# A change to a kernel

A Trainium2 kernel in raw Bass. Each change is traced through the code before it is run; then its result is given, and at the end why.

## The inputs

From the reference program:

~~~python
D_MODEL = 2048
BATCH = 1
SEQ = 256
DEPTH = 1
DEC_BATCH = 8
DEC_SEQ = 4
PAST_LEN = 1024
PAGE_SIZE = 128
D_MIX = D_MODEL
D_SSD = D_MIX // 2
SSD_HEAD_DIM = 64
SSD_HEADS = D_SSD // SSD_HEAD_DIM
SSD_GROUPS = 2
SSD_STATE = 128
SSD_CONV = 4
SSD_CHUNK = 128
CONV_DIM = D_SSD + 2 * SSD_GROUPS * SSD_STATE
D_ATT = D_MIX - D_SSD
ATT_HEAD_DIM = 128
ATT_HEADS = D_ATT // ATT_HEAD_DIM
Q_BLOCK = 128
SB_BIAS_INIT = -7.0
D_FF = 5632
FFN_CONV = 3
IN_DIM = D_SSD + CONV_DIM + SSD_HEADS + 3 * D_ATT
EPS = 1e-6
kernel_name = 'hybrid_ssd_stickbreak_convffn_step'
~~~

The reference program's inputs, by name, type and shape:

~~~text
x_prompt: float32 [1, 256, 2048]
x_sample: float32 [8, 4, 2048]
c_prompt: float32 [1, 2048]
c_sample: float32 [8, 2048]
cache_k: float32 [1, 80, 128, 8, 128]
cache_v: float32 [1, 80, 128, 8, 128]
page_table: int32 [8, 8]
state_ssm: float32 [1, 8, 16, 64, 128]
state_conv: float32 [1, 8, 3, 1536]
state_ffn_conv: float32 [1, 8, 2, 11264]
w_ada: float32 [1, 2048, 12288]
b_ada: float32 [1, 12288]
g_pre_mix: float32 [1, 2048]
g_post_mix: float32 [1, 2048]
g_pre_ffn: float32 [1, 2048]
g_post_ffn: float32 [1, 2048]
w_in: float32 [1, 2048, 5648]
conv_w: float32 [1, 4, 1536]
conv_b: float32 [1, 1536]
dt_bias: float32 [1, 16]
a_log: float32 [1, 16]
d_skip: float32 [1, 16]
g_ssd_norm: float32 [1, 1024]
sb_bias: float32 [1, 8]
w_out: float32 [1, 2048, 2048]
w_ffn_in: float32 [1, 2048, 11264]
ffn_conv_w: float32 [1, 3, 11264]
ffn_conv_b: float32 [1, 11264]
w_ffn_out: float32 [1, 5632, 2048]
~~~

## The kernel

This version passes the check below. Parts that the changes do not touch are left out, as marked.

~~~python
from contextlib import ExitStack
import concourse.bass as bass
from concourse import mybir
F32 = mybir.dt.float32
F32R = mybir.dt.float32r
I32 = mybir.dt.int32
ALU = mybir.AluOpType
ACT = mybir.ActivationFunctionType
ds = bass.ds
P = 128
SSD_CHUNK = 128
KCONV = 4
KFFN = 3
EPS = 1e-6
MC = 4
GC = MC * P
QC = 4
RING = 4
DEPTHS = (8, 7, 6, 5)
HIGH = 3
EXP_AND_LN = "natural_log_exp_and_others"
class Count:
    def __init__(self, eng, sem):
        self.eng, self.sem, self.base, self.n = eng, sem, 0, 0
    def mark(self, ins):
        self.n += 1
        ins.then_inc(self.sem, 1)
# ... lines 28 to 31 left out
    def link(self, ins):
        self.mark(ins)
        self.settle()
# ... lines 35 to 58 left out
def hybrid_step(nc, x_prompt, x_sample, c_prompt, c_sample, cache_k, cache_v, page_table, state_ssm, state_conv,
# ... lines 60 to 63 left out
    _, SEQ, DM = x_prompt.shape
    NB, LS, _ = x_sample.shape
    TS = NB * LS
    T = SEQ + TS
    NT = SEQ // P
    KC = DM // P
    _, _, HS, PD, NS = state_ssm.shape
    DSSD = HS * PD
    SC = DSSD // P
    CD = conv_w.shape[2]
    XC = CD // P
    G = (CD - DSSD) // (2 * NS)
    GCH = SC // G
    _, NPOOL, PAGE, HA, DH = cache_k.shape
    DATT = HA * DH
    AC = DATT // P
    NPG = page_table.shape[1]
    DFF = w_ffn_out.shape[1]
    FC = DFF // P
# ... lines 83 to 85 left out
    ZP, XP, QP, KP, VP = 0, SC, SC + XC, SC + XC + AC, SC + XC + 2 * AC
# ... lines 87 to 114 left out
    with ctx:
        BASE = -(-nc.sbuf_base // 32) * 32
        at = lambda name, shape, off, dt=F32: nc.alloc_sbuf_tensor_at(name, shape, dt, offset=BASE + off)
        CH = T * 4
        UNIT = QC * GC * 4
        WREG = RING * UNIT
# ... lines 121 to 138 left out
        ones = keep("ones", [P, P])
        incl = keep("incl", [P, P])
        later = keep("later", [P, P])
        cmask = keep("cmask", [P, 3 * P])
        sel = keep("sel", [HS, SC, P])
# ... lines 144 to 146 left out
        dtb, nega, dskip, eps = (small[0:n, i:i + 1] for i, n in enumerate((HS, HS, HS, P)))
        sbb, dskE = small[:, 4:4 + HA], small[:, 4 + HA:4 + HA + SC]
        fourth = small[:, 4 + HA + SC:]
        incl_s = keep("incl_s", [TS, TS])
        later_s = keep("later_s", [TS, TS])
# ... lines 152 to 156 left out
        dA_tok = keep("dA_tok", [P, NT + 1, HS])
        dt_tok = keep("dt_tok", [P, NT + 1, HS])
        dend_tok = keep("dend_tok", [P, NT + 2, HS])
        D = cur[0]
# ... lines 161 to 182 left out
        oT = at("oT", [P, AC, T], WREG + 8192)
# ... lines 184 to 191 left out
        cout = at("cout", [27 * 4, 3, P], WREG + 26624 + 1536)
        zrow = at("zrow", [P, 2, P], WREG + 17408)
        later_pages = at("later_pages", [P, NPG, HA, LS], WREG + 21504)
        qmask = at("qmask", [P, HA * (HQ + LS)], WREG + 22528)
        orow = at("orow", [P, 2, P], D + 32768)
        sp_new = at("sp_new", [TS, HA, TS], WREG + 30848)
        xc = at("xc", [P, XC, T], D)
# ... lines 199 to 227 stand in the diff
        yhi = at("yhi", [P, SC, T], D, F32R)
        ylo = at("ylo", [P, SC, T], D + SC * CH, F32R)
        mT = at("mT", [P, KC, T], D + 16 * CH)
        sq2 = at("sq2", [P, KC, T], D + 32 * CH)
# ... lines 232 to 257 left out
        ps = ctx.enter_context(nc.psum_tensor("ps", [P, 8, 512], F32))
# ... lines 259 to 277 left out
        z_full, z_e, z_sp, tail_full, w_e, w_ready, o_full, o_out = (
            sem(n) for n in ("z_full", "z_e", "z_sp", "tail_full", "w_e", "w_ready", "o_full", "o_out"))
# ... lines 280 to 283 left out
        zrow_out, z_T, dn_suffix, orow_out, o_T = (sem(n) for n in ("zrow_out", "z_T", "dn_suffix", "orow_out", "o_T"))
        qb_ready, page_scored, page_summed = sem("qb_ready"), sem("page_scored"), sem("page_summed")
        dn_na, dn_e, dn_sp, dtail_full, dn_d, dn_w, do_out = (
            sem(n) for n in ("dn_na", "dn_e", "dn_sp", "dtail_full", "dn_d", "dn_w", "do_out"))
        ov_hi, ov_lo = sem("ov_hi"), sem("ov_lo")
        conv_done, silu_done = sem("conv_done"), sem("silu_done")
        g2 = sem("g2")
        seg_full, steps_ready, dec_ready, sco_ready, yd_full, yd_out = (
            sem(n) for n in ("seg_full", "steps_ready", "dec_ready", "sco_ready", "yd_full", "yd_out"))
# ... lines 293 to 305 left out
        (dt_na, dt_act, dA_full, dA_ready, ac_full, ac_out, ac_exp, eaE_made,
         acE_full, xdt_full, xdt_out, B_full, bh_out, cbm_made, xde_made, yo_full, yo_out,
         z_silu, y_gated, ysq_ready, y_normed, f_add) = (
            sem(n) for n in ("dt_na", "dt_act", "dA_full", "dA_ready", "ac_full", "ac_out",
# ... lines 310 to 319 left out
        NPAGES = NB * NPG
# ... lines 321 to 378 left out
        PARTS = (slice(0, 2), slice(2, 4), slice(4, 8), slice(8, 12), slice(12, 16))
        block = ctx.enter_context(nc.Block())
        @block.sync
        def _(sp):
            pos = Place()
            def load(src):
                u = pos.u
                if ring.free[u]:
                    sp.wait_ge(w_used, ring.free[u])
                sp.dma_start(landed_at(u), src).then_inc(raw_full[ring.slot[u]], 16)
                pos.u += 1
            def rows(w, j, col):
# ... lines 391 to 404 left out
            sp.wait_ge(w_used, BEFORE_OUT)
            sp.wait_ge(in_misc, 16 * 6)
            for i, (kind, n) in enumerate(PAGE_ORDER):
                place = PAGE_PLACE[i]
                if place in PAGE_PLACE[:i]:
                    old, last = PAGE_ORDER[max(j for j in range(i) if PAGE_PLACE[j] == place)]
                    if old == "k":
                        sp.wait_ge(kT_full, 2 * (last + 1))
                    else:
                        sp.wait_ge(page_summed, last + 1)
                pg = sp.value_load(ptab[0:1, n:n + 1], min_val=0, max_val=NPOOL - 1)
# ... lines 416 to 422 stand in the diff
                    if kind == "a":
                        ada()
                    else:
                        q, g = product_of(pos.g)
                        load(rows(w_out_v, q, g * GC))
                        pos.g += 1
            for b in range(NB):
                if b == 2:
                    sp.wait_ge(silu_done, 1)
                    sp.wait_ge(dA_full, 1)
                    mixing(OUTPUT[:EARLY])
                if b >= 2:
                    sp.wait_ge(hn_out, b - 1)
                sp.dma_start(h0[:, b % 2], state_ssm[0, b].rearrange("(c a) d n -> (a d) c n", a=P // PD))\
                    .then_inc(h0_full[b % 2], 16)
            for half in range(2):
                sp.wait_ge(hn_dma[half], 16 * (NB // 2))
# ... lines 440 to 452 left out
            for n in range(2 * NT + 2):
                t, late = divmod(n, 2)
                cols = slice(DM - GC, DM) if late else slice(0, DM - GC)
                sp.wait_ge(y_ready, n + 1)
                if t < NT:
                    sp.dma_start(y_prompt[0, t * P:(t + 1) * P, cols], x2tok[:, t, cols]).then_inc(y_dma, 16)
                else:
                    sp.dma_start(y_sample.rearrange("b t d -> (b t) d")[:, cols], x2tok[0:TS, t, cols]).then_inc(y_dma, 16)
            sp.wait_ge(y_dma, 16 * (2 * NT + 2))
        @block.gpsimd
        def _(pool):
# ... lines 464 to 504 left out
            pool.memset(dA_tok[:], 0.0).then_inc(consts, 1)
            pool.memset(dt_tok[:], 0.0).then_inc(consts, 1)
# ... lines 507 to 514 left out
            pool.dma_start(sbb[:], sb_bias.to_broadcast([P, HA])).then_inc(in_misc, 16)
            pool.dma_start(wdt[:], w_in_v[:, COL_DT:COL_Q].rearrange("(k p) n -> p k n", p=P)).then_inc(in_misc, 16)
            pool.dma_start(ptab[:], page_table.rearrange("b n -> (b n)").unsqueeze(0)).then_inc(in_misc, 16)
# ... lines 518 to 520 left out
            def queries(b):
                pool.tensor_copy(own, proj[:, QP:QP + AC, SEQ + LS * b:SEQ + LS * (b + 1)]).then_inc(qb_ready, 1)
# ... lines 523 to 555 left out
            def contexts(r, first):
                for s, u in ((0, ug), (1, uv)):
                    chunks = ds(r * MC + s * FC, MC)
# ... lines 559 to 562 left out
                for s, u in ((0, ug), (1, uv)):
                    chunks = ds(r * MC + s * FC, MC)
# ... lines 565 to 586 left out
        def _(pe):
            pos = Place()
            mm = nc.tensor.matmul
            def tr(out, in_, k):
                return nc.tensor.transpose(out, in_, ident[0:k, 0:k])
# ... lines 592 to 685 left out
            for n in range(4 * NT):
                t, g = divmod(n, 4)
                bank = (1 + n) % 8
# ... lines 689 to 771 left out
            def tail(k):
                pe.wait_ge(z_sp, k + 1)
                o, sp = ps[:, 6], psp[k % 2]
# ... lines 775 to 781 left out
            def attended(k, n):
                h = k - 1
                pe.wait_ge(w_ready, k + 1)
                if k:
                    pe.wait_ge(o_out, k)
                if sums_ahead(n):
                    pe.wait_ge(do_out, sums_ahead(n))
# ... lines 789 to 811 left out
            def scores_of(f):
# ... lines 813 to 817 left out
                if f:
                    pe.wait_ge(zrow_out, f)
# ... lines 820 to 824 left out
            def scores_T(f):
                pe.wait_ge(zrow_out, f + 1)
                if f % 2 == 0 and f:
                    pe.wait_ge(dn_d, f // 2)
                tr(ps[:, 3, (f % 2) * P:(f % 2 + 1) * P], zrow[:, f % 2, :], P).then_inc(z_T, 1)
# ... lines 830 to 838 left out
            def page_sum(n):
# ... lines 840 to 851 left out
                i.then_inc(page_summed, 1)
            def sums_T(b, n):
                pe.wait_ge(orow_out, b + 1)
                pe.wait_ge(o_out, heads_ahead(n))
                if b:
                    pe.wait_ge(do_out, b)
# ... lines 858 to 863 stand in the diff
                if head_at(n, 6) is not None:
                    attended(head_at(n, 6), n)
                if head_at(n, 0) is not None:
# ... lines 867 to 869 left out
                if n % 4 == 0 and 4 <= n <= NPAGES:
# ... lines 871 to 875 left out
                if n % NPG == 4 and 12 <= n < NPAGES + 12:
                    tails((n - 12) // NPG)
                if n % NPG == 5 and 21 <= n:
                    sums_T((n - 21) // NPG, n)
                if n == NPAGES + 2:
                    pe.wait_ge(w_d, HA + 1)
# ... lines 882 to 938 stand in the diff
                    pe.wait_ge(dec_ready, c - 1 + (c >= 4))
                mm(ps[:, 4 * (c % 2), :], later[:], steps[c % 2][:].rearrange("p a t i -> p (a t i)"),
                   start=True, stop=True).then_inc(seg_full, 1)
            def sample_sums():
                pe.wait_ge(steps_ready, 3)
                mm(ps[0:TS, 1, :], later_s[:], steps_s[:].rearrange("p h i -> p (h i)"), start=True, stop=True)\
                    .then_inc(seg_full, 1)
# ... lines 946 to 955 left out
            def y_samples():
                pe.wait_ge(sco_ready, 5)
                for c in range(SC):
                    for a in range(2):
                        h = 2 * c + a
                        i = mm(ps[a * PD:(a + 1) * PD, 1, c * TS:(c + 1) * TS], xdt_tok[0:TS, NT, h * PD:(h + 1) * PD],
                               sco_s[:, h, :], start=True, stop=True)
                i.then_inc(yd_full, 1)
# ... lines 964 to 974 stand in the diff
            i.then_inc(yo_full, 1)
            for c in range(SC):
                o = ps[:, 6 + c // 4, (c % 4) * P:(c % 4 + 1) * P]
                mm(o, xde[:, 1, c * P:(c + 1) * P], B_tok[:, 0, c // GCH, :], start=True, stop=False)
                i = mm(o, xde[:, 2, c * P:(c + 1) * P], B_tok[:, 1, c // GCH, :], start=False, stop=True)
            i.then_inc(yo_full, 1)
# ... lines 981 to 990 left out
            for b in range(NB):
# ... lines 992 to 1001 left out
                for g in range(G):
                    i = mm(ps[0:TS, 4 + g, :], c_own[:, b, g, :], h0T[b % 2][:, g * GCH * P:(g + 1) * GCH * P],
                           start=(b == 0), stop=(b == NB - 1), skip_group_check=True)
                i.then_inc(ys_full, 1)
            pe.wait_ge(ysrow_out, 1)
            for c in range(SC):
# ... lines 1008 to 1014 stand in the diff
                        pe.wait_ge(root_ready, 1 + G)
                    ada()
                else:
# ... lines 1018 to 1020 left out
                    product(lambda k: (yhi[:, k, :], ylo[:, k, :]) if k < SC else (ohi[:, k - SC, :], olo[:, k - SC, :]))
# ... lines 1022 to 1139 left out
        def _(act):
# ... lines 1141 to 1169 left out
            def modulate(f, hi_, shift, part):
# ... lines 1171 to 1180 left out
                fn(hi_[:, p % 2] if f is h_quarter else hi_[:, part], f, ACT.Copy).then_inc(h_hi, 1)
                modulated[0] = n
            def hi():
# ... lines 1184 to 1190 left out
                fn(high_of(g), landed_at(u), ACT.Copy).then_inc(hi_ready, 1)
                pos.g += 1
            for g in range(4):
                act.wait_ge(x_T, g + 2)
                fn(xT[:, 4 * g:4 * g + 4, 0:P], ps[:, 1 + g, :].rearrange("p (m w) -> p m w", m=4), ACT.Copy).then_inc(x_out, 1)
# ... lines 1196 to 1207 left out
            def from_psum(dst, n, i):
# ... lines 1209 to 1213 left out
                fn(dst, ps[:, 2 * (p % 3):2 * (p % 3) + 2, 0:T], ACT.Copy).then_inc(pair_act, 1)
# ... lines 1215 to 1236 left out
            fn(cout[:], ps[0:108, 4, 0:3 * P].rearrange("p (c f) -> p c f", c=3), ACT.Copy).then_inc(ccol_out, 1)
# ... lines 1238 to 1244 left out
            def weighted(k):
# ... lines 1246 to 1248 left out
                fn(extent(pw[k % 2], k), extent(pz[k % 2], k), ACT.Exp).then_inc(w_e, 1)
            def attended(k):
                act.wait_ge(o_full, k + 1)
                dst = o_new[:].rearrange("p h t -> p (h t)") if k == 0 else oT[:, k - 1, 0:SEQ]
                fn(dst, ps[:, 5, 0:SEQ], ACT.Copy).then_inc(o_out, 1)
# ... lines 1254 to 1259 left out
            def weights(b):
                act.wait_ge(dn_d, b + 1)
                if b >= 2:
                    act.wait_ge(page_summed, (b - 1) * NPG)
                fn(dw[:, b % 2], dz[:], ACT.Exp).then_inc(dn_w, 1)
            def soft_pages(b):
                act.wait_ge(dn_na, b + 1)
                c.link(fn(da[:], da[:], ACT.Exp))
                fn(da[:], da[:], ACT.Ln, bias=1.0).then_inc(dn_e, 1)
            def dt_logs():
                act.wait_ge(in_misc, 16 * 6)
                fn(nega[:], nega[:], ACT.Exp).then_inc(dt_act, 1)
                act.wait_ge(dt_na, 1)
                fn(t2[:], t2[:], ACT.Exp).then_inc(dt_act, 1)
# ... lines 1274 to 1279 stand in the diff
                    act.wait_ge(z_T, f - 1)
                fn(zrow[:, f % 2, :], ps[:, 2, 0:P], ACT.Copy).then_inc(zrow_out, 1)
            def rows_of_sums(b):
                act.wait_ge(page_summed, NPG * (b + 1))
                if b:
                    act.wait_ge(o_T, b)
                fn(orow[:].rearrange("p b x -> p (b x)"), ps[:, 4, 0:2 * P], ACT.Copy).then_inc(orow_out, 1)
            for n in range(LAST_SLOT):
# ... lines 1288 to 1299 left out
                if head_at(n, 1) is not None:
                    exps(head_at(n, 1))
                if head_at(n, 4) is not None:
# ... lines 1303 to 1330 stand in the diff
                    act.wait_ge(sco_ready, k - 1 + (k >= 6))
                fn(dec[k % 2][:].rearrange("p a t i -> p (a t i)"), ps[:, 4 * (k % 2), :], ACT.Exp).then_inc(dec_ready, 1)
# ... lines 1333 to 1338 stand in the diff
                if b >= 2:
                    act.wait_ge(ys_full, b - 1)
                fn(h0T[b % 2][:].rearrange("p (b x) -> p b x", b=2), ps[:, 0:2, :], ACT.Copy).then_inc(h0T_out, 1)
# ... lines 1342 to 1345 left out
            fn(ysrow[:].rearrange("p (g x) -> p g x", g=G), ps[0:TS, 4:6, :], ACT.Copy).then_inc(ysrow_out, 1)
# ... lines 1347 to 1388 left out
            def high_g(r):
# ... lines 1390 to 1392 left out
                fn(ghi[:], gt[:], ACT.Copy).then_inc(f_hi, 1)
            def out_of_psum(r, s):
# ... lines 1395 to 1399 left out
                fn(u[:, :, SEQ + 2:UP].rearrange("p m (b t) -> p m b t", b=NB)[:, :, :, 2:2 + LS],
                   ps[:, 4 * s:4 * s + 4, SEQ:T].rearrange("p m (b t) -> p m b t", b=NB), ACT.Copy).then_inc(f_u, 1)
# ... lines 1402 to 1430 left out
            fn(ghi2[:], gt[:], ACT.Copy).then_inc(f_hi, 1)
# ... lines 1432 to 1434 left out
            def rows_of_x2(n):
# ... lines 1436 to 1438 left out
                fn(x2tok[0:w, t, g * GC:(g + 1) * GC], ps[0:w, 3 + n % 2, :], ACT.Copy).then_inc(x_out, 1)
# ... lines 1440 to 1471 left out
        def _(dve):
            pos = Place()
            c = Count(dve, dve_c)
            tt, ts, stt, cp = dve.tensor_tensor, dve.tensor_scalar, dve.scalar_tensor_tensor, dve.tensor_copy
            MUL, ADD, SUB, MIN, MAX = ALU.mult, ALU.add, ALU.subtract, ALU.min, ALU.max
# ... lines 1477 to 1481 left out
            def contexts():
                lo()
                dve.wait_ge(rows_T, 3)
                rows = ctxT[:].rearrange("p (g c) r -> p c r g", c=11)
# ... lines 1486 to 1518 left out
            def quarter(p, meanwhile=lambda: None):
                part = slice(4 * p, 4 * p + 4)
# ... lines 1521 to 1536 left out
            def prepare(f, src, scale, shift, g, lo_, hi_, before):
# ... lines 1538 to 1544 left out
                def low(p):
                    part = PARTS[p]
# ... lines 1547 to 1581 left out
            for g in range(4):
                dve.wait_ge(x_T, 6 + g)
                cp(xT[:, 4 * g:4 * g + 4, P:2 * P], ps[:, (5 + g) % 8, :].rearrange("p (m w) -> p m w", m=4)).then_inc(rows_out, 1)
            dve.wait_ge(sum_ready, 1)
            cp(rT[:], ps[:, 5, 0:T]).then_inc(rows_out, 1)
# ... lines 1587 to 1607 left out
            def conv_rows():
# ... lines 1609 to 1612 left out
                for g in range(4):
                    chunks = slice(XP + 3 * g, XP + 3 * g + 3)
# ... lines 1615 to 1659 left out
            def softplus(k):
                z, sp = extent(pz[k % 2], k), extent(psp[k % 2], k)
# ... lines 1662 to 1664 left out
                if k == 0:
                    tt(sp_new[:], h_t(sp), mask_s, MUL).then_inc(z_sp, 1)
                else:
                    tt(edges(sp), edges(sp), edges(cmask[:]), MUL).then_inc(z_sp, 1)
            def logs_of(k):
                dve.wait_ge(tail_full, k + 1)
                z = extent(pz[k % 2], k)
                tt(z, z, extent(ps[:, 6, 0:3 * P], k), SUB).then_inc(w_d, 1)
# ... lines 1673 to 1679 left out
            def k_half(n):
# ... lines 1681 to 1683 left out
                cp(keys_of(n)[:, 4:8, :], ps[:, keys_bank(n, 1), :].rearrange("p (h x) -> p h x", h=4)).then_inc(kT_dve, 1)
            cw = lambda k, x: vecT[:, 1, V_CW + k * XC + x:V_CW + k * XC + x + 1]
            taps = [vecT[:, 1, v:v + XC].unsqueeze(2).unsqueeze(3).to_broadcast([P, XC, NB, LS])
                    for v in [V_CW + k * XC for k in range(KCONV)] + [V_CB]]
# ... lines 1688 to 1704 stand in the diff
            def conv_prompt_part(xs):
                for x in xs:
                    i = ts(xraw[:, x, 0:SEQ], proj[:, XP + x, 0:SEQ], cw(KCONV - 1, x), vecT[:, 1, V_CB + x:V_CB + x + 1], MUL, ADD)
                c.link(i)
                for d in range(1, KCONV):
                    for x in xs:
                        i = stt(xraw[:, x, d:SEQ], proj[:, XP + x, 0:SEQ - d], cw(KCONV - 1 - d, x), xraw[:, x, d:SEQ], MUL, ADD)
# ... lines 1712 to 1731 left out
            def log_weights(b):
                dve.wait_ge(dtail_full, b + 1)
                tt(flat(dz), flat(dz), ps[:, 3, NPG * HQ:2 * NPG * HQ], SUB).then_inc(dn_d, 1)
            def softplus_pages(b):
                dve.wait_ge(dn_e, b + 1)
                stt(flat(dsp), flat(dz), 0.0, flat(da), MAX, ADD).then_inc(dn_sp, 1)
# ... lines 1738 to 1741 left out
                tt(later_pages[:, 0:4], da[:, 0:4], da[:, 4:], ADD).then_inc(dn_suffix, 1)
                cp(later_pages[:, 4:], da[:, 4:]).then_inc(dn_suffix, 1)
                c.link(tt(flat(dz), flat(dz), flat(dsp), SUB))
            def scored(b):
                if b:
                    dve.wait_ge(dn_w, b)
                dve.wait_ge(z_T, 2 * (b + 1))
                c.link(stt(flat(dz), ps[:, 3, 0:NPG * HQ], SCALE, flat(zbias), MUL, ADD))
                stt(flat(da), flat(dz), -1.0, flat(dz), MUL, MIN).then_inc(dn_na, 1)
            def summed(b):
# ... lines 1752 to 1757 stand in the diff
                if n < NPAGES and not keys_by_act(n):
                    k_half(n)
                if n % NPG == 6 and 22 <= n:
                    summed((n - 22) // NPG)
# ... lines 1762 to 1767 left out
                if n % NPG == 1 and 9 <= n < NPAGES + 9:
                    scored((n - 9) // NPG)
                if n % NPG == 2 and 10 <= n < NPAGES + 10:
                    softplus_pages((n - 10) // NPG)
# ... lines 1772 to 1781 stand in the diff
                    logs_of(head_at(n, 3))
# ... lines 1783 to 1826 stand in the diff
                    dve.wait_ge(yd_full, k - 1)
                pair = lambda a: a.rearrange("p a t i -> p a (t i)")
                tt(pair(sco[k % 2][:]), pair(dec[k % 2][:]), cbm[:, k // GCH, 0:SEQ].unsqueeze(1).to_broadcast([P, 2, SEQ]), MUL)\
                    .then_inc(sco_ready, 1)
            def weigh_samples():
                dve.wait_ge(dec_ready, 3)
                groups = sco_s[:].rearrange("p (g h) i -> p g h i", g=G)
                tt(groups, groups, cbm[0:TS, :, SEQ:T].unsqueeze(2).to_broadcast([TS, G, HS // G, TS]), MUL).then_inc(sco_ready, 1)
            def diag_out(k):
                dve.wait_ge(yd_full, k + 1)
                stt(yT[:, k, 0:SEQ], xc[:, k, 0:SEQ], dskE[:, k:k + 1], ps[:, 2 + k % 2, 0:SEQ], MUL, ADD).then_inc(yd_out, 1)
            dve.wait_ge(cbm_made, 1)
            for k in range(SC):
# ... lines 1840 to 1846 left out
                if k == 4:
                    c.mark(tt(yT[:, :, SEQ:T], xc[:, 0:SC, SEQ:T], dskE[:].unsqueeze(2).to_broadcast([P, SC, TS]), MUL))
            diag_out(SC - 1)
            dve.wait_ge(yd_full, SC + 1)
            c.settle()
# ... lines 1852 to 1858 stand in the diff
            cp(hnew[:, 1].rearrange("p (b c) n -> p b (c n)", b=2), ps[:, 6:8, :]).then_inc(yo_out, 1)
            c.link(dve.memset(c_own[:], 0.0))
            for b in range(NB):
                i = cp(c_own[:, b, :, b * LS:(b + 1) * LS], xc[:, SC + G:SC + 2 * G, SEQ + b * LS:SEQ + (b + 1) * LS])
# ... lines 1863 to 1891 left out
            def branch_samples(p):
                part = slice(4 * p, 4 * p + 4)
# ... lines 1894 to 1896 left out
            def sums_of_rows(n):
                dve.wait_ge(sum_ready, n)
                cp(rT[:], ps[:, 5, 0:T]).then_inc(rows_out, 1)
# ... lines 1900 to 1932 left out
            for p in range(4):
                part = slice(4 * p, 4 * p + 4)
                c.link(tt(mT[:, part], mT[:, part], rT[:].unsqueeze(1).to_broadcast([P, 4, T]), MUL))
                tt(xT[:, part], xT[:, part], mT[:, part], ADD).then_inc(x2_ready, 1)
# ... lines 1937 to 2071 left out
~~~

## The check

Each version is built for the chip and then run in the instruction-level simulator with its race detector on. The run must end, and the outputs must be finite and agree with the reference within bounds. A version can fail by a data race, a semaphore race, a deadlock, NaN or inf, wrong values, a read of memory that it has not written, or a refusal by the build. The simulator fills memory that was never written with NaN and refuses most reads of bytes that still belong to an earlier tile.

## Change 1, to the kernel above

~~~diff
--- before.py
+++ after.py
@@ -199,29 +199,29 @@
         xraw = at("xraw", [P, XC, T], 0)
         ctmp = at("ctmp", [P, XC, TS], 13824)
         dtT, dA_T, t1, t2, t3 = (at(n, [HS, T], 15360 + CH * i) for i, n in enumerate(("dtT", "dA_T", "t1", "t2", "t3")))
-        xdt_tok = at("xdt_tok", [P, NT + 1, DSSD], D + 13824)
+        xdt_tok = at("xdt_tok", [P, NT + 1, DSSD], D + 87552)
         xde_s = at("xde_s", [TS, DSSD], D + 26112)
-        B_tok = at("B_tok", [P, NT + 1, G, NS], D + 30208)
-        yoff_s = at("yoff_s", [P, SC, TS], D + 35328)
+        B_tok = at("B_tok", [P, NT + 1, G, NS], D + 33792)
+        yoff_s = at("yoff_s", [P, SC, TS], D + 32256)
         xde = at("xde", [P, 3, DSSD], D + 46080)
         yT = at("yT", [P, SC, T], D + 59904)
         ohi = at("ohi", [P, AC, T], D + 69120, F32R)
         olo = at("olo", [P, AC, T], D + 78336, F32R)
-        h0 = at("h0", [P, 2, SC, NS], D + 87552)
-        h0T = [at(f"h0T{k}", [P, DSSD], off) for k, off in enumerate((D + 95744, D + 13824))]
-        c_own = at("c_own", [P, NB, G, TS], D + 17920)
-        ysrow = at("ysrow", [TS, DSSD], D + 19968)
+        h0 = at("h0", [P, 2, SC, NS], D + 13824)
+        h0T = [at(f"h0T{k}", [P, DSSD], off) for k, off in enumerate((D + 87552, D + 91648))]
+        c_own = at("c_own", [P, NB, G, TS], D + 95744)
+        ysrow = at("ysrow", [TS, DSSD], D + 55296)
         steps = [at(f"steps{k}", [P, 2, NT, P], WREG + 2048 * k) for k in range(2)]
         steps_s = at("steps_s", [TS, HS, TS], WREG + 4096)
-        sco_s = at("sco_s", [TS, HS, TS], WREG + 30080)
+        sco_s = at("sco_s", [TS, HS, TS], WREG + 24576)
         hnew = at("hnew", [P, 2, SC, NS], WREG)
         eaE = at("eaE", [P, SC, P + TS], WREG + 8192)
-        cbm = at("cbm", [P, G, T], WREG + 13312)
-        dec, sco = ([at(f"{n}{k}", [P, 2, NT, P], WREG + off) for k, off in enumerate(o)]
-                    for n, o in (("dec", (15616, 17920)), ("sco", (20224, 27776))))
-        h1T = at("h1T", [P, DSSD], WREG + 22528)
-        acT = at("acT", [HS, T], WREG + 26624)
-        bm_s = at("bm_s", [TS, G, NS], D + 33280)
+        cbm = at("cbm", [P, G, T], WREG + 28800)
+        dec, sco = ([at(f"{n}{k}", [P, 2, NT, P], off) for k, off in enumerate(o)]
+                    for n, o in (("dec", (D + 22016, D + 24064)), ("sco", (WREG + 20224, WREG + 22528))))
+        h1T = at("h1T", [P, DSSD], D + 46080)
+        acT = at("acT", [HS, T], WREG + 31104)
+        bm_s = at("bm_s", [TS, G, NS], D + 30208)
         ytmp = at("ytmp", [P, SC, P], WREG + 15616)
         rg = at("rg", [P, G, T], D + 55296)
         sq1 = at("sq1", [P, SC, T], D + 46080)
@@ -416,7 +416,7 @@
                 cache = cache_k if kind == "k" else cache_v
                 sp.dma_start(pages[:, place], cache[0][ds(pg, 1)].rearrange("o k h d -> (o k) h d"))\
                     .then_inc(page_full[place], 16)
-            sp.wait_ge(o_out, HA + 1)
+            sp.wait_ge(page_summed, NPAGES - 2)
             sp.wait_ge(tok_dma, 16 * 6)
             def mixing(kinds):
                 for kind in kinds:
@@ -858,6 +858,52 @@
                 for half in range(2):
                     i = tr(ps[:, 5, half * P:(half + 1) * P], orow[:, half, :], P)
                 i.then_inc(o_T, 1)
+            def step_rows():
+                pe.wait_ge(zrow_out, NPAGES // 4)
+                pe.wait_ge(dt_na, 2)
+                for t in range(NT + 1):
+                    w = P if t < NT else TS
+                    tr(ps[0:w, 2, t * HS:(t + 1) * HS], dA_T[:, t * P:t * P + w], HS)
+                    i = tr(ps[0:w, 2, P + t * HS:P + (t + 1) * HS], dtT[:, t * P:t * P + w], HS)
+                i.then_inc(dA_full, 1)
+            def decay_rows():
+                pe.wait_ge(dA_ready, 1)
+                for t in range(NT):
+                    mm(ps[0:HS, 2, 192 + t * P:192 + (t + 1) * P], dA_tok[:, t, :], incl[:], start=True, stop=True)
+                mm(ps[0:HS, 2, 192 + SEQ:192 + T], dA_tok[0:TS, NT, :], incl_s[:], start=True, stop=True)
+                mm(ps[:, 2, 0:HS], later[:], dA_tok[:, 0, :], start=True, stop=True)
+                mm(ps[:, 2, HS:2 * HS], later[:], dA_tok[:, 0, :], start=True, stop=False)
+                mm(ps[:, 2, HS:2 * HS], ones[:], dA_tok[:, 1, :], start=False, stop=True)
+                mm(ps[:, 2, 2 * HS:3 * HS], later[:], dA_tok[:, 1, :], start=True, stop=True)
+                mm(ps[0:TS, 2, 3 * HS:4 * HS], later_s[:], dA_tok[0:TS, NT, :], start=True, stop=True).then_inc(ac_full, 1)
+            def x_rows(t):
+                w = P if t < NT else TS
+                bank = (0, 6, 0)[t]
+                if t == 0:
+                    pe.wait_ge(silu_done, 1)
+                    pe.wait_ge(ac_out, 1)
+                if t == 2:
+                    pe.wait_ge(xdt_out, 1)
+                for c in range(SC):
+                    i = tr(ps[0:w, bank + c // 4, (c % 4) * P:(c % 4 + 1) * P], xc[:, c, t * P:t * P + w], P)
+                i.then_inc(xdt_full, 1)
+            def b_times_c():
+                pe.wait_ge(dn_d, NB)
+                pe.wait_ge(ac_exp, 1)
+                for g in range(G):
+                    for t in range(NT + 1):
+                        w = P if t < NT else TS
+                        i = mm(ps[0:w, 3 - g, t * P:t * P + w], xc[:, SC + g, t * P:t * P + w],
+                               xc[:, SC + G + g, t * P:t * P + w], start=True, stop=True)
+                i.then_inc(B_full, 1)
+            def b_rows():
+                pe.wait_ge(xdt_out, 2)
+                for t in range(NT + 1):
+                    w = P if t < NT else TS
+                    for g in range(G):
+                        i = tr(ps[0:w, 6 + t // 2, (t % 2) * G * NS + g * NS:(t % 2) * G * NS + (g + 1) * NS],
+                               xc[:, SC + g, t * P:t * P + w], P)
+                i.then_inc(B_full, 1)
             for n in range(LAST_SLOT):
                 if n < NPAGES:
                     page_T(n)
@@ -882,57 +928,31 @@
                     for c in range(SC):
                         i = mm(ps[:, 6, c:c + 1], sel[:, c, :], dskip[:], start=True, stop=True)
                     i.then_inc(ac_full, 1)
-            pe.wait_ge(do_out, NB)
-            pe.wait_ge(dt_na, 2)
-            for t in range(NT + 1):
-                w = P if t < NT else TS
-                tr(ps[0:w, 0, t * HS:(t + 1) * HS], dA_T[:, t * P:t * P + w], HS)
-                i = tr(ps[0:w, 0, P + t * HS:P + (t + 1) * HS], dtT[:, t * P:t * P + w], HS)
-            i.then_inc(dA_full, 1)
-            pe.wait_ge(silu_done, 1)
-            for t in range(NT + 1):
-                w = P if t < NT else TS
-                for c in range(SC):
-                    i = tr(ps[0:w, 2 * (t + 1) + c // 4, (c % 4) * P:(c % 4 + 1) * P], xc[:, c, t * P:t * P + w], P)
-                i.then_inc(xdt_full, 1)
-            pe.wait_ge(dA_ready, 1)
-            for t in range(NT):
-                mm(ps[0:HS, 1, t * P:(t + 1) * P], dA_tok[:, t, :], incl[:], start=True, stop=True)
-            mm(ps[0:HS, 1, SEQ:T], dA_tok[0:TS, NT, :], incl_s[:], start=True, stop=True)
-            mm(ps[:, 0, 0:HS], later[:], dA_tok[:, 0, :], start=True, stop=True)
-            mm(ps[:, 0, HS:2 * HS], later[:], dA_tok[:, 0, :], start=True, stop=False)
-            mm(ps[:, 0, HS:2 * HS], ones[:], dA_tok[:, 1, :], start=False, stop=True)
-            mm(ps[:, 0, 2 * HS:3 * HS], later[:], dA_tok[:, 1, :], start=True, stop=True)
-            mm(ps[0:TS, 0, 3 * HS:4 * HS], later_s[:], dA_tok[0:TS, NT, :], start=True, stop=True).then_inc(ac_full, 1)
-            pe.wait_ge(xdt_out, 1)
-            for t in range(NT + 1):
-                w = P if t < NT else TS
+                if n == NPAGES + 1:
+                    step_rows()
+                if n == NPAGES + 3:
+                    decay_rows()
+                if n == NPAGES + 6:
+                    x_rows(0)
+                    x_rows(1)
+                    b_times_c()
+                if n == NPAGES + 7:
+                    x_rows(2)
+                if n == NPAGES + 8:
+                    b_rows()
+            pe.wait_ge(xdt_out, 3)
+            pe.wait_ge(cbm_made, 1)
+            def first_state():
+                pe.wait_ge(bh_out, 1)
+                pe.wait_ge(xde_made, 1)
                 for g in range(G):
-                    i = tr(ps[0:w, 2 + t // 2, (t % 2) * G * NS + g * NS:(t % 2) * G * NS + (g + 1) * NS],
-                           xc[:, SC + g, t * P:t * P + w], P)
-            i.then_inc(B_full, 1)
-            pe.wait_ge(xdt_out, 2)
-            for g in range(G):
-                for t in range(NT + 1):
-                    w = P if t < NT else TS
-                    i = mm(ps[0:w, 4 + g, t * P:t * P + w], xc[:, SC + g, t * P:t * P + w],
-                           xc[:, SC + G + g, t * P:t * P + w], start=True, stop=True)
-            i.then_inc(B_full, 1)
-            pe.wait_ge(xdt_out, 3)
-            pe.wait_ge(ac_out, 1)
-            for c in range(SC):
-                if c >= 2:
-                    pe.wait_ge(eaE_made, c - 1)
-                mm(ps[:, 6 + c % 2, 0:P + TS], sel[:, c, :], acT[:, P:T], start=True, stop=True).then_inc(acE_full, 1)
-            pe.wait_ge(ac_exp, 1)
-            pe.wait_ge(bh_out, 1)
-            pe.wait_ge(xde_made, 1)
-            pe.wait_ge(xdt_out, 3)
-            for g in range(G):
-                i = mm(ps[:, g, :], B_tok[:, 0, g, :], xde[:, 0, g * GCH * P:(g + 1) * GCH * P], start=True, stop=True)
-            i.then_inc(yo_full, 1)
-            pe.wait_ge(cbm_made, 1)
-            pe.wait_ge(bh_out, 2)
+                    i = mm(ps[:, 6 + g, :], B_tok[:, 0, g, :], xde[:, 0, g * GCH * P:(g + 1) * GCH * P], start=True, stop=True)
+                i.then_inc(yo_full, 1)
+            def decays_of(bank, chunks):
+                pe.wait_ge(bh_out, 2)
+                for c in chunks:
+                    i = mm(ps[:, bank, (c % 3) * (P + TS):(c % 3 + 1) * (P + TS)], sel[:, c, :], acT[:, P:T], start=True, stop=True)
+                i.then_inc(acE_full, 1)
             def decay_sums(c):
                 pe.wait_ge(steps_ready, c + 1 + (c >= 2))
                 if c >= 2:
@@ -964,11 +984,19 @@
             decay_sums(0)
             decay_sums(1)
             sample_sums()
+            first_state()
             for c in range(SC):
                 if c + 2 < SC:
                     decay_sums(c + 2)
                 y_diag(c)
+                if c == 1:
+                    decays_of(6, range(0, 3))
+                    decays_of(7, range(3, 6))
+                if c == 3:
+                    pe.wait_ge(eaE_made, 1)
+                    decays_of(6, range(6, SC))
             y_samples()
+            pe.wait_ge(eaE_made, 3)
             for c in range(SC):
                 i = mm(ps[:, 4 + c // 4, (c % 4) * P:(c % 4 + 1) * P], h1T[:, c * P:(c + 1) * P],
                        xc[:, SC + G + c // GCH, P:2 * P], start=True, stop=True)
@@ -1008,7 +1036,7 @@
                 i = mm(ps[:, 0, c * TS:(c + 1) * TS], ysrow[:, c * P:(c + 1) * P], ident[0:TS, 0:TS], start=True, stop=True)
             i.then_inc(ys_T_full, 1)
             pe.wait_ge(hn_out, NB)
-            pe.wait_ge(ov_lo, 1)
+            pe.wait_ge(ov_lo, 2)
             for kind in OUTPUT:
                 if kind == "a":
                     if pos.ada == FIRST + MIXER.count("a"):
@@ -1274,6 +1302,7 @@
                 act.wait_ge(dt_act, 2)
                 act.preload_act_table_set("natural_log")
                 fn(dtT[:], t2[:], ACT.Ln, bias=1.0).then_inc(dt_act, 1)
+                act.preload_act_table_set(EXP_AND_LN)
             def rows_of_scores(f):
                 act.wait_ge(page_scored, f + 1)
                 if f >= 2:
@@ -1303,28 +1332,31 @@
                     weighted(head_at(n, 4))
                 if n % 4 == 0 and 4 <= n <= NPAGES:
                     rows_of_scores(n // 4 - 1)
-                if n == NPAGES + 5:
+                if n == 7:
                     dt_logs()
+                if n == NPAGES + 2:
                     act.wait_ge(conv_done, 1)
                     act.wait_ge(kT_full, 2 * NPAGES)
                     fn(xc[:], xraw[:], ACT.Silu).then_inc(silu_done, 1)
-            act.preload_act_table_set(EXP_AND_LN)
-            act.wait_ge(o_out, HA + 1)
+                    act.preload_act_table_set(EXP_AND_LN)
+                if n == NPAGES + 5:
+                    act.wait_ge(ac_full, 2)
+                    for t in range(4):
+                        w = P if t < 3 else TS
+                        i = fn(dend_tok[0:w, t, :], ps[0:w, 2, t * HS:(t + 1) * HS], ACT.Exp)
+                    i.then_inc(ac_exp, 1)
+                if n == NPAGES + 8:
+                    act.wait_ge(B_full, 2)
+                    fn(B_tok[:, 0:2], ps[:, 6, :].rearrange("p (t g n) -> p t g n", t=2, g=G), ACT.Copy)
+                    fn(B_tok[0:TS, 2], ps[0:TS, 7, 0:G * NS].rearrange("p (g n) -> p g n", g=G), ACT.Copy).then_inc(bh_out, 1)
+                    act.wait_ge(o_out, HA + 1)
+                    fn(ohi[:, :, 0:SEQ], oT[:, :, 0:SEQ], ACT.Copy).then_inc(ov_hi, 1)
             act.wait_ge(do_out, NB)
-            fn(ohi[:], oT[:], ACT.Copy).then_inc(ov_hi, 1)
-            act.wait_ge(ac_full, 2)
-            for t in range(4):
-                w = P if t < 3 else TS
-                i = fn(dend_tok[0:w, t, :], ps[0:w, 0, t * HS:(t + 1) * HS], ACT.Exp)
-            i.then_inc(ac_exp, 1)
-            act.wait_ge(B_full, 1)
-            fn(B_tok[:, 0:2], ps[:, 2, :].rearrange("p (t g n) -> p t g n", t=2, g=G), ACT.Copy)
-            fn(B_tok[0:TS, 2], ps[0:TS, 3, 0:G * NS].rearrange("p (g n) -> p g n", g=G), ACT.Copy).then_inc(bh_out, 1)
-            for k in range(SC):
-                act.wait_ge(acE_full, k + 1)
-                fn(eaE[:, k, :], ps[:, 6 + k % 2, 0:P + TS], ACT.Exp).then_inc(eaE_made, 1)
-            act.wait_ge(yo_full, 1)
-            fn(h1T[:].rearrange("p (g x) -> p g x", g=G), ps[:, 0:2, :], ACT.Copy).then_inc(bh_out, 1)
+            fn(ohi[:, :, SEQ:T], oT[:, :, SEQ:T], ACT.Copy).then_inc(ov_hi, 1)
+            def decays_out(k, bank, chunks):
+                act.wait_ge(acE_full, k)
+                fn(eaE[:, chunks, :], ps[:, bank, 0:(chunks.stop - chunks.start) * (P + TS)].rearrange("p (c x) -> p c x", x=P + TS),
+                   ACT.Exp).then_inc(eaE_made, 1)
             for k in range(SC):
                 act.wait_ge(seg_full, k + 1 + (k >= 2))
                 if k >= 2:
@@ -1333,6 +1365,14 @@
                 if k == 1:
                     act.wait_ge(seg_full, 3)
                     fn(sco_s[:].rearrange("p h i -> p (h i)"), ps[0:TS, 1, :], ACT.Exp).then_inc(dec_ready, 1)
+                    act.wait_ge(yo_full, 1)
+                    fn(h1T[:].rearrange("p (g x) -> p g x", g=G), ps[:, 6:8, :], ACT.Copy).then_inc(bh_out, 1)
+                if k == 3:
+                    act.wait_ge(ov_lo, 2)
+                    decays_out(1, 6, slice(0, 3))
+                    decays_out(2, 7, slice(3, 6))
+                if k == 5:
+                    decays_out(3, 6, slice(6, SC))
             fn(proj[:, ZP:ZP + SC, :], proj[:, ZP:ZP + SC, :], ACT.Silu).then_inc(z_silu, 1)
             for b in range(NB):
                 act.wait_ge(h0T_full, b + 1)
@@ -1688,17 +1728,21 @@
             def dt_raw():
                 c.link(ts(t1[:], dtraw[:], dtb[:], None, ADD))
                 stt(t2[:], t1[:], -1.0, t1[:], MUL, MIN).then_inc(dt_na, 1)
-            def dt_soft():
-                dve.wait_ge(dt_act, 1)
-                c.link(ts(nega[:], nega[:], -1.0, None, MUL))
-                dve.wait_ge(dt_act, 3)
-                c.link(ts(t3[:], t2[:], 1.0, None, ADD))
-                c.link(ts(t3[:], t3[:], 1.0, None, SUB))
-                c.link(ts(dA_T[:], t3[:], 0.0, None, ALU.is_equal))
-                c.mark(tt(t3[:], t3[:], dA_T[:], ADD))
-                c.link(tt(dtT[:], dtT[:], dA_T[:], ADD))
-                c.mark(dve.reciprocal(t3[:], t3[:]))
-                c.link(tt(dtT[:], dtT[:], t2[:], MUL))
+            def dt_soft(part):
+                if part == 0:
+                    dve.wait_ge(dt_act, 1)
+                    c.link(ts(nega[:], nega[:], -1.0, None, MUL))
+                    dve.wait_ge(dt_act, 3)
+                    c.link(ts(t3[:], t2[:], 1.0, None, ADD))
+                    c.link(ts(t3[:], t3[:], 1.0, None, SUB))
+                    c.link(ts(dA_T[:], t3[:], 0.0, None, ALU.is_equal))
+                    c.mark(tt(t3[:], t3[:], dA_T[:], ADD))
+                    c.link(tt(dtT[:], dtT[:], dA_T[:], ADD))
+                    return
+                if part == 1:
+                    c.mark(dve.reciprocal(t3[:], t3[:]))
+                    c.link(tt(dtT[:], dtT[:], t2[:], MUL))
+                    return
                 c.link(tt(dtT[:], dtT[:], t3[:], MUL))
                 c.link(stt(dtT[:], t1[:], 0.0, dtT[:], MAX, ADD))
                 ts(dA_T[:], dtT[:], nega[:], None, MUL).then_inc(dt_na, 1)
@@ -1752,6 +1796,36 @@
                 dve.wait_ge(o_T, b + 1)
                 tt(oT[:, :, b * LS + SEQ:(b + 1) * LS + SEQ], ps[:, 5, 0:2 * P].rearrange("p (h x) -> p h x", h=HA)[:, :, 0:LS],
                    o_new[:, :, b * LS:(b + 1) * LS], ADD).then_inc(do_out, 1)
+            heads = lambda a: a.rearrange("p (h d) -> p h d", d=PD)
+            def state_inputs():
+                dve.wait_ge(dA_ready, 1)
+                for t in range(NT + 1):
+                    w, bank = P if t < NT else TS, (0, 6, 0)[t]
+                    dve.wait_ge(xdt_full, t + 1)
+                    tt(heads(xdt_tok[0:w, t]), ps[0:w, bank:bank + 2, :].rearrange("p b (h d) -> p (b h) d", d=PD),
+                       dt_tok[0:w, t, :].unsqueeze(2).to_broadcast([w, HS, PD]), MUL).then_inc(xdt_out, 1)
+                dve.wait_ge(B_full, 1)
+                for g in range(G):
+                    tt(cbm[:, g, 0:SEQ].rearrange("p (t l) -> p t l", t=NT), ps[:, 3 - g, 0:SEQ].rearrange("p (t l) -> p t l", t=NT),
+                       incl[:].unsqueeze(1).to_broadcast([P, NT, P]), MUL)
+                    i = tt(cbm[0:TS, g, SEQ:T], ps[0:TS, 3 - g, SEQ:T], incl_s[:], MUL)
+                i.then_inc(cbm_made, 1)
+                steps_of(0)
+                steps_of(1)
+                tt(steps_s[:], incl_s[:].unsqueeze(1).to_broadcast([TS, HS, TS]),
+                   dA_tok[0:TS, NT, :].unsqueeze(2).to_broadcast([TS, HS, TS]), MUL).then_inc(steps_ready, 1)
+                dve.wait_ge(xdt_out, 3)
+                dve.wait_ge(ac_exp, 1)
+                for n, t in ((0, 0), (1, 0), (2, 1)):
+                    i = tt(heads(xde[:, n]), heads(xdt_tok[:, t]), dend_tok[:, n, :].unsqueeze(2).to_broadcast([P, HS, PD]), MUL)
+                i.then_inc(xde_made, 1)
+                dve.wait_ge(ov_hi, 1)
+                tt(olo[:, :, 0:SEQ], oT[:, :, 0:SEQ], ohi[:, :, 0:SEQ].bitcast(F32), SUB).then_inc(ov_lo, 1)
+            def steps_of(k):
+                if k >= 2:
+                    dve.wait_ge(seg_full, k - 1 + (k >= 4))
+                two = dA_tok[:, 0:NT, 2 * k:2 * k + 2].rearrange("p t h -> p h t").unsqueeze(3).to_broadcast([P, 2, NT, P])
+                tt(steps[k % 2][:], incl[:].unsqueeze(1).unsqueeze(2).to_broadcast([P, 2, NT, P]), two, MUL).then_inc(steps_ready, 1)
             dve.wait_ge(ccol_out, 1)
             dve.memset(ps[:, 4, 0:2 * P], 0.0)
             for n in range(LAST_SLOT):
@@ -1772,10 +1846,10 @@
                 if n % NPG == 4 and 12 <= n < NPAGES + 12:
                     log_weights((n - 12) // NPG)
                 mixer_part(n)
-                if n == NPAGES + 2:
+                if n == 4:
                     dt_raw()
-                if n == NPAGES + 8:
-                    dt_soft()
+                if n in (8, 11, 13):
+                    dt_soft((8, 11, 13).index(n))
                 if head_at(n, 0) is not None:
                     z_of(head_at(n, 0))
                 if head_at(n, 3) is not None:
@@ -1783,44 +1857,21 @@
                 if n == NPAGES + 3:
                     dve.wait_ge(ac_full, 1)
                     c.mark(cp(dskE[:], ps[:, 6, 0:SC]))
-            dve.wait_ge(ov_hi, 1)
-            tt(olo[:], oT[:], ohi[:].bitcast(F32), SUB).then_inc(ov_lo, 1)
-            dve.wait_ge(dA_full, 1)
-            for rows, at_ in ((dA_tok, 0), (dt_tok, P)):
-                cp(rows[:, 0:NT, :].rearrange("p t h -> p (t h)"), ps[:, 0, at_:at_ + NT * HS])
-                i = cp(rows[0:TS, NT, :], ps[0:TS, 0, at_ + NT * HS:at_ + (NT + 1) * HS])
-            i.then_inc(dA_ready, 1)
-            heads = lambda a: a.rearrange("p (h d) -> p h d", d=PD)
-            dve.wait_ge(dA_ready, 1)
-            for t in range(NT + 1):
-                w = P if t < NT else TS
-                dve.wait_ge(xdt_full, t + 1)
-                tt(heads(xdt_tok[0:w, t]), ps[0:w, 2 * (t + 1):2 * (t + 1) + 2, :].rearrange("p b (h d) -> p (b h) d", d=PD),
-                   dt_tok[0:w, t, :].unsqueeze(2).to_broadcast([w, HS, PD]), MUL).then_inc(xdt_out, 1)
-            dve.wait_ge(ac_full, 2)
-            cp(acT[:], ps[0:HS, 1, 0:T]).then_inc(ac_out, 1)
-            def steps_of(k):
-                if k >= 2:
-                    dve.wait_ge(seg_full, k - 1 + (k >= 4))
-                two = dA_tok[:, 0:NT, 2 * k:2 * k + 2].rearrange("p t h -> p h t").unsqueeze(3).to_broadcast([P, 2, NT, P])
-                tt(steps[k % 2][:], incl[:].unsqueeze(1).unsqueeze(2).to_broadcast([P, 2, NT, P]), two, MUL).then_inc(steps_ready, 1)
-            dve.wait_ge(xdt_out, 3)
-            dve.wait_ge(ac_exp, 1)
-            for n, t in ((0, 0), (1, 0), (2, 1)):
-                tt(heads(xde[:, n]), heads(xdt_tok[:, t]), dend_tok[:, n, :].unsqueeze(2).to_broadcast([P, HS, PD]), MUL)
+                if n == NPAGES + 3:
+                    dve.wait_ge(dA_full, 1)
+                    for rows, at_ in ((dA_tok, 0), (dt_tok, P)):
+                        cp(rows[:, 0:NT, :].rearrange("p t h -> p (t h)"), ps[:, 2, at_:at_ + NT * HS])
+                        i = cp(rows[0:TS, NT, :], ps[0:TS, 2, at_ + NT * HS:at_ + (NT + 1) * HS])
+                    i.then_inc(dA_ready, 1)
+                if n == NPAGES + 5:
+                    dve.wait_ge(ac_full, 2)
+                    cp(acT[:], ps[0:HS, 2, 192:192 + T]).then_inc(ac_out, 1)
+                if n == NPAGES + 6:
+                    state_inputs()
+            dve.wait_ge(ov_hi, 2)
+            tt(olo[:, :, SEQ:T], oT[:, :, SEQ:T], ohi[:, :, SEQ:T].bitcast(F32), SUB).then_inc(ov_lo, 1)
             tt(heads(xde_s[:]), heads(xdt_tok[0:TS, NT]), dend_tok[0:TS, 3, :].unsqueeze(2).to_broadcast([TS, HS, PD]), MUL)\
                 .then_inc(xde_made, 1)
-            dve.wait_ge(ov_lo, 1)
-            dve.wait_ge(B_full, 2)
-            for g in range(G):
-                tt(cbm[:, g, 0:SEQ].rearrange("p (t l) -> p t l", t=NT), ps[:, 4 + g, 0:SEQ].rearrange("p (t l) -> p t l", t=NT),
-                   incl[:].unsqueeze(1).to_broadcast([P, NT, P]), MUL)
-                i = tt(cbm[0:TS, g, SEQ:T], ps[0:TS, 4 + g, SEQ:T], incl_s[:], MUL)
-            i.then_inc(cbm_made, 1)
-            steps_of(0)
-            steps_of(1)
-            tt(steps_s[:], incl_s[:].unsqueeze(1).to_broadcast([TS, HS, TS]),
-               dA_tok[0:TS, NT, :].unsqueeze(2).to_broadcast([TS, HS, TS]), MUL).then_inc(steps_ready, 1)
             def weigh(k):
                 dve.wait_ge(dec_ready, k + 1 + (k >= 2))
                 if k >= 2:
@@ -1852,7 +1903,7 @@
             tt(yT[:, :, SEQ:T], yT[:, :, SEQ:T], ps[:, 1, 0:SC * TS].rearrange("p (c x) -> p c x", c=SC), ADD).then_inc(yd_out, 1)
             dve.wait_ge(yd_out, SC + 1)
             dve.wait_ge(yo_full, 2)
-            dve.wait_ge(eaE_made, SC)
+            dve.wait_ge(eaE_made, 3)
             c.link(tt(ytmp[:], eaE[:, :, 0:P], ps[:, 4:6, :].rearrange("p b (c x) -> p (b c) x", c=4), MUL))
             tt(yT[:, :, P:2 * P], yT[:, :, P:2 * P], ytmp[:], ADD).then_inc(yo_out, 1)
             dve.wait_ge(yo_full, 3)
~~~

### Trace

1. Hunks in order.
- Layout: `xdt_tok`, `B_tok`, `yoff_s`, `h0`, `h0T`, `c_own`, `ysrow`, `sco_s`, `cbm`, `dec`, `sco`, `h1T`, `acT`, `bm_s` move.
- SP: `o_out, HA + 1` becomes `page_summed, NPAGES - 2`.
- PE: five helpers run in slots 65, 67, 70, 71, 72, using banks 2, 0/1, 6/7, 3/2. The old block goes. `first_state` and `decays_of` use banks 6/7, and `ov_lo` 2 replaces 1.
- ACT: `dt_logs` at 7, Silu at 66, `dend_tok` exp at 69, `B_tok` and prompt `ohi` at 72, and three `decays_out`.
- DVE: `dt_raw` at 4, `dt_soft` at 8/11/13, row copies at 67, `acT` at 69, `state_inputs` at 70. `eaE_made` target is 3.

2. Sizes: T=288, CH=1152, TS=32, HS=16, SC=8, G=2, NPAGES=64, WREG=32768. In D:
- `xc` 0..13824, `h0` ..22016, `dec` ..26112, `xde_s` ..30208, `bm_s` ..31232.
- `yoff_s` 32256..33280, `B_tok` 33792..36864.
- `xde` 46080..58368, `yT` 59904..69120, `ohi`/`olo` ..87552, `xdt_tok` ..99840.

Intended overlaps are `h1T` on `xde[:,0]`, `ysrow` on `xde[:,2]`, and `h0T0`, `h0T1`, `c_own` on `xdt_tok` 0, 1, 2.

3. WREG offsets: `steps` and `steps_s` 0..6144, `eaE` 8192..13312 under `oT` (8192..17408), `ytmp` 15616..19712, `sco` 20224..22272 and 22528..24576, `sco_s` ..26624, `cbm` 28800..31104, `acT` ..32256. `sp_new` (30848..31872) lies under `cbm` and `acT`. One use of it belongs to the first head's tail. PE passes `w_d, HA + 1` at slot 66 before `decay_rows`, so `acT` at 69 comes later than that use.

4. `eaE` over `oT`: does a reader remain? ACT at k=3 waits `ov_lo, 2`, posted after both DVE reads of `oT`. The two `ohi` copies are earlier on ACT, and `ov_hi` 1 and 2 are waited on by DVE before those posts. Ordered.

5. Step times: DVE slot 4 posts `dt_na` 1, ACT slot 7 posts `dt_act` 1..3, and DVE slot 8 waits for 3. Parts 1 and 2 follow linked writes and end with `dt_na` 2. The scratch is 15360..21120 of the ring. Its other tenants at slot 4 stand in left-out allocation lines. The table goes back to `EXP_AND_LN` after `natural_log` and after Silu, so later Exp calls have their set.

6. Bank 2: PE slot 65 waits `zrow_out, 16`, the last score row. Step rows use columns 0..48 and 128..176. DVE slot 67 copies them and posts `dA_ready`. PE slot 67 then writes 0..64 and 192..480, inside 512. Each group opens and closes in sequence, so the whole-bank clearing of written-bits stated in the Trainium skill's PSUM page harms no open sum. `b_times_c` reuses the bank after `ac_out` (in `x_rows(0)`) and `ac_exp`.

7. Do ACT and DVE meet in bank 2? After `ac_full` 2, ACT slot 69 reads columns 0..64 and DVE slot 69 reads `ps[0:HS, 2, 192:192 + T]`. No line orders them. The same page says two engines reading one bank and quadrant collide on silicon. The bytes are disjoint and both are reads. Whether the detector reports read against read is not given, so this stays open as a risk.

8. Bank 3 is free by `dn_d, NB`. `x_rows(0)` fills 0/1 and `x_rows(1)` fills 6/7. The `dskE` read of bank 6 precedes `ac_out` on DVE's FIFO. `x_rows(2)` waits `xdt_out` 1, and `b_rows` waits 2. `first_state` waits `bh_out` 1 before rewriting 6/7. `decay_sums(0)` and `sample_sums` use 0 and 1 after `xdt_out, 3`. `y_diag` uses 2/3 after `cbm_made`.

9. Circular wait at slots 70..72? DVE slot 70 runs `summed(6)` first, needing PE slot 69. It then waits for `xdt_full` 1..3, `B_full` 1, and finally `ov_hi` 1. PE 70 needs `ac_out` (DVE 69), `dn_d` 8 (DVE 68) and `ac_exp` (ACT 69). PE 71 needs the first `xdt_out`, PE 72 the second. ACT 72 needs `B_full` 2 from PE 72, then posts `ov_hi`. `sums_T(7)` at 77 needs `do_out` 7, already posted by `summed(6)`. No cycle shows.

10. Silu at 66 waits for `conv_done`, whose post is in left-out mixer lines. A slot of 66 or earlier certainly closes. Even slot 68 only needs PE 66..68 and DVE 67, whose printed waits reach back to earlier ACT slots.

11. Decays: PE c=1 writes three 160-column pieces (480) to bank 6, and three to 7, after `bh_out` 2. ACT k=1 posts that after `yo_full` 1. ACT k=3 exps both. PE c=3 has run `decay_sums(5)`, whose target `dec_ready` 5 is posted before `decays_out`. It then waits `eaE_made` 1 and rewrites bank 6. ACT k=5 needs `seg_full` 7, already issued, and `acE_full` 3. PE waits `eaE_made` 3 before the state sums in 6/7. Counts 3 and 3 agree.

12. `xde_made` 1 no longer covers `xde_s`, now the second post. Its reader is in left-out lines after `y_samples`. That waits `sco_ready` 5, which DVE posts later than the `xde_s` write. The vector queue is strict FIFO and the increment sits on a later DVE instruction, so the weaker count need not expose the write.

13. Waits removed with the old PE block: `do_out, NB`. Bank 4: `sums_T(7)` waits `orow_out` 8 before `decay_sums(1)`. Bank 5: `summed(7)` precedes weighing, hence `sco_ready`, before state outputs. `dec` over the page area is written by ACT after its own `do_out, NB`.

14. SP: `h0` may start with pages 62 and 63 unsummed. `orow` at D+32768 and Silu's `kT_full` wait suggest eight 4096-byte places below it. With value pages in the upper four, 62 and 63 sit from 24576 up, above 22016. The placement itself is left out. `mixing` at b=2 waits `silu_done` and `dA_full`, covering `xraw`, `dA_T` and `dtT`. Old `dA_full` also implied `do_out` 8. Decode buffers in the rest of the ring area would be exposed, but no printed line puts one there.

15. Late overlaps: ACT writes `h1T` after `yo_full` 1. `h0T` follows `h0T_full`, issued after every `y_diag` and `y_samples`. `c_own` is cleared after `yd_full, SC + 1`, past the last read of `xdt_tok[2]`. `ysrow` follows PE's reads of `xde`.

16. Weighing: no printed line gives a certain fault. The riskiest new accesses are early ring and `h0` loads beside unfinished page sums, held by `page_summed, NPAGES - 2`, `silu_done` and `dA_full`, plus the bank 2 read pair of step 7. The forecast is a pass, with a data race as the main alternative.

Verdict before the run: it passes the check (chance of passing: 64 in 100).

### Result

The version failed with a data race.

~~~text
PsumBankConflict: PSUM bank conflict (core 0): Activation READ(ps) and the earlier DVE READ(ps) both use PSUM bank 2, partitions 0-31, and nothing orders them: the earlier instruction is DVE instruction #472 and engine Activation is only synchronized with DVE instructions through #471.
Prior Instruction I-18917 : DVE TensorCopy wait:S[ac_full]>=2 out=[dt.float32@acT_154_set:[[288, 16], [1, 288]]] in=[dt.float32@ps_set+1216:[[4096, 16], [1, 288]]]  update:S[ac_out]++1
Current Instruction I-16980 : ACT Activation wait:S[ac_full]>=2 out=[dt.float32@dend_tok_76_set:[[64, 128], [1, 16]]] in=[dt.float32@ps_set+1024:[[4096, 128], [1, 16]], 0, 1, 0] func=ActivationFunctionType.Exp 
~~~

## Trying a fix

Step 7 of the trace found this fault and left it open. The Prior Instruction, DVE #472, is the `acT` copy at `ps_set+1216`, 192 words into bank 2; the Current Instruction is the `dend_tok` exp at `ps_set+1024`, the bank's start. Activation is synchronized only through #471. The exp must wait for `ac_out`.

~~~diff
--- before.py
+++ after.py
@@ -1342,4 +1342,5 @@
                 if n == NPAGES + 5:
                     act.wait_ge(ac_full, 2)
+                    act.wait_ge(ac_out, 1)
                     for t in range(4):
                         w = P if t < 3 else TS
~~~

The post of `ac_out` sits on the DVE copy itself, so each exp now starts after that read of bank 2, and `b_times_c` still waits for both readers. The copy needs `ac_full` 2 and, in the printed lines, no ACT work behind the exp, so no circular wait appears. Left-out slot work, tenants of the moved buffers and the early `h0` and ring loads could hide a second race. A pass is more likely than not. Chance of passing: 77 in 100.

The patched version failed with a data race.

~~~text
RaceCondition: Single-core race (core 0)
WRITE(rawx_77) without proper synchronization with prior op READ(h0T1_139) which is PE instruction #4609, but this WRITE is only synchronized with PE instructions through #4608. The current op is SDMA packets on HWDGE queue of SP (qSPDynamicHW) engines 0,1,2,3,4,5,6,7,8,9,10,11,12,13,14,15 (#261 on engine 0).
Prior Instruction I-8503 :  PE Matmult wait:S[h0T_out]>=8 out=[dt.float32@ps_set+2048:[[4096, 32], [1, 512]]] in=[dt.float32@h0T1_139_set:[[1024, 128], [1, 512]], dt.float32@c_own_140_set+448:[[512, 128], [1, 32]]] start_tensor_calc=False stop_tensor_calc=True tile_size=(128, 32) tile_position=(0, 0) 
[cut]
~~~

### A second try, on top of the first

The bank conflict is gone; a race it hid shows, in a message that is cut. The current op, SDMA packets on `qSPDynamicHW`, writes `rawx_77` over `h0T1`, still read by PE #4609; they are synchronized through PE #4608. That Matmult waits `h0T_out` 8 and reads `c_own` at word 448, 7 times 64: sample 7, group 0. Change 1 moved `h0T` to D+87552 and D+91648, formerly `h0`. The `hn_dma` waits likely reach back to #4608, through sample 7's state output; they never needed the product after it. SP must wait for `ys_full` 8, posted by the group 1 product. Placed right behind the `hn_dma` waits it precedes every later load and also covers `h0T0` and `c_own`, whose last reads are the same products.

~~~diff
--- before.py
+++ after.py
@@ -438,4 +438,5 @@
             for half in range(2):
                 sp.wait_ge(hn_dma[half], 16 * (NB // 2))
+            sp.wait_ge(ys_full, NB)
             mixing(OUTPUT[EARLY:])
             def fo(r):
~~~

PE posts `ys_full` once per sample, so `NB` is reached after #4609 and its group 1 partner, and later SP loads start behind both reads. Those products need only `h0` loads already issued, `h0T_out` and earlier vector work, so the new wait should close no circle. The declaration of `rawx` and the body of `landed_at`, which picks a load's target, are left out. Another tenant of the moved buffers, or a wrong value the race hid, is the main remaining risk. Chance of passing: 77 in 100.

The patched version passed the check.

The run confirms both waits together; it does not test the second alone and is no chip run. The patch cures both faults and keeps the new layout. It gives up the overlap of the two bank 2 reads, and any overlap of later SP loads with the last sample products. Which load writes `rawx` is left out, so whether a narrower place for the wait would do cannot be shown. "whose last reads are the same products" is false of `h0T0`: `h0T[b % 2]` makes its last reader sample 6. That the `hn_dma` waits reach back to PE's state output was a guess at left-out lines.

## Why change 1 failed

The Trainium skill's PSUM page decides the first fault: two engines may not touch one bank and quadrant at once, two reads included, even at disjoint columns. Before the change the reads used banks 0 and 1. On a chip (not run) the page reports `PSUM_COLLISION`, status 1004 and mostly wrong data for readers that overlap in time.

The second rule: a DMA may overwrite a buffer that a compute instruction reads only once it is ordered behind the last such reader, here by a wait that covers it. Before the change those bytes held `h0`, not `h0T`. A wait that sufficed for `h0` then stopped short of the product that reads `h0T`.

The trace in hindsight. Step 7 found the exact pair and wrote "No line orders them", then left it open with "Whether the detector reports read against read is not given", and step 16 forecast a pass. The PSUM page that step 7 itself used includes reads against reads. An unordered pair of that kind is certain in the program, whatever the timing, and should have outweighed the open space questions. Step 16 named a data race as the alternative, which was right in kind.

The second fault was not foreseen. Step 15 checked what comes before the writes of `h0T` but not what overwrites it afterwards, and step 14 looked only at loads that start early. `rawx` is declared in no printed line, so the race could not be proven beforehand. The printed layout did show that both halves of `h0T` now fill exactly the old range of `h0`, whose later tenant and waits had to be asked about.

Step 2 is slightly off: `ysrow` runs from 55296 to 59392, while `xde` ends at 58368, so it spills 1024 bytes into the gap before `yT` at 59904. That is harmless to `yT`.

To carry over. When a change packs results from separate PSUM banks into one, list every pair of different engines that touches that bank and quadrant, read with read included, and require that each pair is ordered, by a wait on the first access's own increment or through a chain that covers it. A shared wait on the producer orders neither reader against the other. When a buffer moves into another's bytes, check the next tenant too: its wait was chosen for the old buffer's last reader and has to cover the new one's.
